# A change to a kernel

A Trainium2 kernel in raw Bass. Each change is traced through the code before it is run; then its result is given, and at the end why.

## The inputs

From the reference program:

~~~python
D_MODEL = 1024
BATCH = 1
SEQ = 256
DEPTH = 2
N_MIXERS = 2
N_HGRN_LAYERS = (DEPTH + 1) // 2
N_DSA_LAYERS = DEPTH // 2
HGRN_EXPAND = 128
HGRN_HEADS = D_MODEL // HGRN_EXPAND
HGRN_DK = HGRN_EXPAND
HGRN_DV = D_MODEL // HGRN_HEADS
HGRN_CHUNK = 32
ATT_HEADS = 16
ATT_HEAD_DIM = D_MODEL // ATT_HEADS
ATT_KV_HEADS = 2
ATT_GROUP = ATT_HEADS // ATT_KV_HEADS
IDX_HEADS = 8
IDX_HEAD_DIM = 64
TOPK_MAX = 256
Q_BLOCK = 128
DSA_SPLITS = (ATT_HEADS * ATT_HEAD_DIM, ATT_KV_HEADS * ATT_HEAD_DIM, ATT_KV_HEADS * ATT_HEAD_DIM,
              IDX_HEADS * IDX_HEAD_DIM, IDX_HEAD_DIM, IDX_HEADS)
DSA_IN_WIDTH = sum(DSA_SPLITS)
REL_BUCKETS = 32
REL_MAX_DIST = 128
D_FF = 2816
CONV_WIDTH = 3
EPS = 1e-6
NEG_BIG = -1e30
TINY = 1e-30
N_EVEN = (DEPTH + 1) // 2
N_ODD = DEPTH // 2
N_NORMS = 6
D_FF_2 = ((8 * D_MODEL // 3 + 127) // 128) * 128
FFN_RES = 0.5
SB_HEADS = 8
SB_HEAD_DIM = 64
SB_WIDTH = SB_HEADS * SB_HEAD_DIM
SB_BLOCK = 128
CONV_CH = D_MODEL // 2
def setup_inputs(seed=0):
    out = dict(first_inputs(seed))
    for name, value in second_inputs(seed + 1).items():
        if name != "x":
            out[name + "_2"] = value
    return out
def setup_inputs(seed=0):
    import zlib
    import numpy as np
    out = dict(_drawn_inputs(seed))
    spreads = {}
    factors = {'gla_b_gate_2': 8.0}
    for name, (base, spread) in spreads.items():
        noise = np.random.default_rng([zlib.crc32(name.encode()), seed]).standard_normal(out[name].shape)
        drawn = base * np.exp(spread * noise) if base else spread * noise
        out[name] = __import__('jax').numpy.asarray(drawn.astype(out[name].dtype))
    for name, factor in factors.items():
        out[name] = (out[name] * factor).astype(out[name].dtype)
    return out
~~~

## The kernel

This version passes the check below. Parts that the changes do not touch are left out, as marked.

~~~python
from contextlib import ExitStack
import math
import numpy as np
import concourse.bass as bass
from concourse import mybir
F32 = mybir.dt.float32
F32R = mybir.dt.float32r
BF16 = mybir.dt.bfloat16
U8 = mybir.dt.uint8
ALU = mybir.AluOpType
ACT = mybir.ActivationFunctionType
AX_X = mybir.AxisListType.X
P = 128
D = 1024
SEQ = 256
NTB = SEQ // P
NK = D // P
FF = 2816
SLAB = 256
NF = FF // SLAB
RING = 4
EPS = 1e-6
# ... lines 23 to 39 left out
IDENT, CAUSAL, STRICT, TRI, ONES, ONEHOT, ZEROS = 0, 128, 256, 384, 512, 640, 1024
CONST_COLS = ZEROS + 512
# ... lines 42 to 65 left out
    def __call__(self, sem, more=1):
        self.n[sem] = self.n.get(sem, 0) + more
        return self.n[sem]
class Uses:
    def __init__(self):
        self.uses = [0] * RING
        self.dmas = [0] * RING
    def take(self, slot, dmas=1):
# ... lines 74 to 77 left out
    def skip(self, slot, n):
        self.uses[slot] += n
        self.dmas[slot] += 16 * n
def build(nc, A, out):
    with ExitStack() as ctx:
        def sb(name, shape, dt=F32):
            return ctx.enter_context(nc.sbuf_tensor(name, shape, dt))
        def sem(name):
            return ctx.enter_context(nc.semaphore(name))
        raw = [sb(f"raw{s}", [P, 2048]) for s in range(RING)]
        w_hi = [sb(f"w_hi{s}", [P, 2048], F32R) for s in range(RING)]
        w_lo = [sb(f"w_lo{s}", [P, 2048], F32R) for s in range(RING)]
# ... lines 90 to 92 left out
        xn = sb("xn", [P, NTB, D])
        g_hi = sb("g_hi", [P, 2, SEQ], F32R)
        g_lo = sb("g_lo", [P, 2, SEQ], F32R)
        const = sb("const", [P, CONST_COLS])
        level_mask = sb("level_mask", [P, len(LEVELS), P], U8)
        cols = sb("cols", [P, 640])
        small = sb("small", [P, 160])
        arena = sb("arena", [P, 16384])
        ps = ctx.enter_context(nc.psum_tensor("ps", [P, 8, 512], F32))
# ... lines 102 to 104 left out
        ssq = small[:, 0:2]
        ms = small[:, 2:4]
        std = small[:, 4:6]
        rstd = small[:, 6:8]
# ... lines 109 to 131 left out
        gain_row = words(15360, 1024)
        bias_x = words(8192, 16 * 256).rearrange("p (h c) -> p h c", h=ATT_HEADS)
        row_of, row_src, n_rows = {}, [], 0
        for name, src in [
            ("attn_norm", A["attn_norm"].rearrange("l (c p) -> (l c) p", p=P)),
            ("ffn_norm", A["ffn_norm"].rearrange("l (c p) -> (l c) p", p=P)),
            ("hgrn_gate_norm", A["hgrn_gate_norm"]),
            ("hgrn_lower_bounds", A["hgrn_lower_bounds"].rearrange("l (c p) -> (l c) p", p=P)),
            ("norm_g_2", A["norm_g_2"].rearrange("l g (c p) -> (l g c) p", p=P)),
# ... lines 141 to 165 left out
        raw_full = [sem(f"raw_full{s}") for s in range(RING)]
        hi_done = [sem(f"hi_done{s}") for s in range(RING)]
        slab_ready = [sem(f"slab_ready{s}") for s in range(RING)]
        slab_used = [sem(f"slab_used{s}") for s in range(RING)]
# ... lines 170 to 176 left out
        h_ready = sem("h_ready")
        rms_sq, rms_ms, rms_std = sem("rms_sq"), sem("rms_ms"), sem("rms_std")
# ... lines 179 to 184 stand in the diff
        silu_done = [sem(f"silu_done{b}") for b in range(2)]
        gt_done = [sem(f"gt_done{b}") for b in range(2)]
        gt_hi = [sem(f"gt_hi{b}") for b in range(2)]
        g_ready = sem("g_ready")
        dve_step = sem("dve_step")
# ... lines 190 to 209 left out
        def row_slab(w, r0):
            return w[bass.ds(r0, SLAB), :].rearrange("(c p) n -> p c n", p=P)
        def raw_cols(s, a=0, n=SLAB):
            return raw[s][:, :].rearrange("p (c n) -> p c n", c=NK)[:, :, a:a + n]
        def raw_rows(s):
            return raw[s][:, :].rearrange("p (c n) -> p c n", c=2)
# ... lines 216 to 218 left out
        FFNS = [ffn_w[0], ffn_w[1], ffn1_w[0], ffn2_w[0], ffn1_w[1], ffn2_w[1]]
# ... lines 220 to 258 left out
        def _(sp):
            ring = Uses()
            def load(slot, pieces):
                u, _ = ring.take(slot, len(pieces))
                sp.wait_ge(slab_ready[slot], u + 1)
                for dst, src in pieces:
                    sp.dma_start(dst, src).then_inc(raw_full[slot], 16)
            def load_four_columns(w, c0, n, stride=RING * SLAB):
                with sp.Fori(0, n) as i:
                    for s in range(RING):
                        sp.wait_ge(slab_ready[s], i + (ring.uses[s] + 1))
                        sp.dma_start(raw_cols(s), col_slab(w, i * stride + (c0 + s * SLAB))).then_inc(raw_full[s], 16)
# ... lines 271 to 275 left out
            def load_ffn(f):
                up, down = FFNS[f]
                load(0, [(raw_cols(0), col_slab(up, 0))])
                load(1, [(raw_cols(1), col_slab(up, FF))])
                with sp.Fori(0, NF - 1) as i:
                    sp.wait_ge(slab_ready[0], i + (ring.uses[0] + 1))
                    sp.dma_start(raw_cols(0), col_slab(up, i * SLAB + SLAB)).then_inc(raw_full[0], 16)
                    sp.wait_ge(slab_ready[1], i + (ring.uses[1] + 1))
                    sp.dma_start(raw_cols(1), col_slab(up, i * SLAB + (FF + SLAB))).then_inc(raw_full[1], 16)
                    sp.wait_ge(slab_ready[2], i + (ring.uses[2] + 1))
# ... lines 286 to 292 stand in the diff
            for s in range(RING):
                load(s, [(raw_cols(s), col_slab(dsa_in, s * SLAB))])
            k0, k1 = (dsa_in[:, DSA_K + 64 * j:DSA_K + 64 * j + 64].rearrange("(c p) n -> p c n", p=P) for j in range(2))
            ki = dsa_in[:, DSA_KI:DSA_KI + 64].rearrange("(c p) n -> p c n", p=P)
            load(0, [(raw_cols(0, 64 * j, 64), k) for j, k in enumerate([k0, k0, k1, k1])])
            load(1, [(raw_cols(1), col_slab(dsa_in, DSA_QI))])
            load(2, [(raw_cols(2), col_slab(dsa_in, DSA_QI + SLAB))])
            load(3, [(raw_cols(3, 0, 64), ki), (raw_cols(3, 64, 64), ki), (raw_cols(3, P, P), col_slab(dsa_in, DSA_V, P))])
# ... lines 301 to 314 left out
            sp.wait_ge(h_ready, 2 * 11)
# ... lines 316 to 318 left out
        def _(pool):
            ring = Uses()
            def low(slot, u):
                pool.wait_ge(hi_done[slot], u + 1)
                pool.tensor_tensor(w_lo[slot][:, :], raw[slot][:, :], w_hi[slot][:, :].bitcast(F32), ALU.subtract)\
                    .then_inc(slab_ready[slot], 1)
            def low_one(slot):
                u, _ = ring.take(slot)
                low(slot, u)
            def low_four(n):
                with pool.Fori(0, n) as i:
                    for s in range(RING):
                        low(s, i + ring.uses[s])
                for s in range(RING):
                    ring.skip(s, n)
            def low_ffn():
# ... lines 335 to 345 stand in the diff
            low_one(0)
            low_four(1)
# ... lines 348 to 350 left out
            low_one(0)
            low_one(1)
# ... lines 353 to 356 left out
            low_one(0)
            low_four(1)
            low_ffn()
        @block.scalar
# ... lines 361 to 366 stand in the diff
                consts += 16
            def link(ins):
                ins.then_inc(act_step, 1)
                act.wait_ge(act_step, want(act_step))
            def high(slot, u, full):
                act.wait_ge(raw_full[slot], full)
                act.wait_ge(slab_used[slot], u + 1)
                act.activation(w_hi[slot][:, :], raw[slot][:, :], ACT.Copy).then_inc(hi_done[slot], 1)
            def high_one(slot, dmas=1):
                high(slot, *ring.take(slot, dmas))
            def high_four(n):
                with act.Fori(0, n) as i:
                    for s in range(RING):
# ... lines 380 to 390 stand in the diff
                        act.wait_ge(turned, want(turned))
# ... lines 392 to 404 stand in the diff
                q0 = f * NF
                def up_done(b, i):
                    if b == 0:
                        act.wait_ge(up_half, i + (q0 + 1))
                    else:
                        act.wait_ge(slab_used[1], i + (b1 - 1 + 2))
                def start_gate(b, i):
                    up_done(b, i)
                    bank = ps[:, 4 + b, :]
# ... lines 414 to 420 left out
                    else:
                        act.activation(ff_s[:, b, :], bank[:, 0:SEQ], ACT.Silu).then_inc(silu_done[b], 1)
                def conv_silu(b, i):
                    act.wait_ge(conv_done[b], i + (f_conv * NF + 1))
                    act.activation(ff_s[:, b, :], ff_c[:, b, 0, :], ACT.Silu).then_inc(silu_done[b], 1)
                def split(b, i):
                    act.wait_ge(gt_done[b], i + (q0 + 2))
                    if b == 0:
# ... lines 429 to 435 stand in the diff
                    if conv:
                        conv_silu(0, i)
                    if not last:
# ... lines 439 to 458 stand in the diff
            for p0, t, k, src in row_src:
                fetch(rows[p0:p0 + k, t, :], src)
            fetch(rel_bias_sb[0:BUCKETS, :], A["rel_bias"])
            high_one(0)
# ... lines 463 to 474 left out
            def linear_attention(H):
                e, cross = la["e"], la["cross"]
                act.wait_ge(la_q, want(la_q))
                act.activation(la["qt"], la["q"], ACT.Copy)
                act.activation(la["kt"], la["k"], ACT.Copy).then_inc(la_init, 1)
                for m in LEVELS + [P]:
                    act.wait_ge(la_diff, want(la_diff))
                    act.activation(e, e, ACT.Exp).then_inc(la_exp, 1)
                act.wait_ge(la_scores, want(la_scores, 8 * (H // 2) + H // 4))
                act.activation(cross[:, 0:H * P], ps[:, 0:H // 4, :].rearrange("p b n -> p (b n)"), ACT.Copy)\
                    .then_inc(la_cross, 1)
                act.wait_ge(la_out, want(la_out))
# ... lines 487 to 489 left out
                act.wait_ge(la_ms, want(la_ms))
                act.activation(head_std[:, 0:2 * H], head_ms[:, 0:2 * H], ACT.Sqrt).then_inc(la_std, 1)
# ... lines 492 to 523 left out
            for tb in range(NTB):
                S = (tb + 1) * P
# ... lines 526 to 532 left out
            def exps(n):
                S = (n // ATT_HEADS + 1) * P
# ... lines 535 to 537 left out
            def copy_turned(n):
                S = (n // ATT_HEADS + 1) * P
# ... lines 540 to 552 left out
            high_one(0)
            high_one(1)
            norm("ffn_norm", 1, 3)
            ffn(True, 1, 1)
            def fetch_gain(src):
                act.dma_start(gain_row, src.unsqueeze(0).broadcast_to([P, D])).then_inc(gain_in, 16)
            def pre(l, g, updates):
                norm("norm_g_2", l * 6 + g, updates)
# ... lines 561 to 568 stand in the diff
                act.wait_ge(h_ready, 2 * updates)
                fetch_gain(A["norm_g_2"][l, 1])
# ... lines 571 to 577 stand in the diff
                high_one(3)
                act.wait_ge(h_ready, 2 * updates)
                fetch_gain(A["norm_g_2"][l, 3])
                if l == 0:
                    hyb = hyb_views()
                    high_four(1)
                    high_one(0)
                    high_one(1)
# ... lines 586 to 611 left out
                    act.activation(ln_std, ln_mv.rearrange("p (b s) -> p b s", s=2)[:, :, 1], ACT.Sqrt).then_inc(cv_std, 1)
# ... lines 613 to 619 left out
                else:
# ... lines 621 to 634 left out
                    link(act.activation(la["e"], la["x"], ACT.Abs))
                    link(act.activation(la["e"], la["e"], ACT.Exp, scale=-1.0))
                    act.activation(la["e"], la["e"], ACT.Ln, bias=1.0).then_inc(gate_ln, 1)
                    linear_attention(GLA_HEADS)
# ... lines 639 to 645 stand in the diff
                fetch_gain(A["norm_g_2"][l, 5])
                ffn(False, 0, 3 + 2 * l)
# ... lines 648 to 654 stand in the diff
            used, want = [0] * RING, Tally()
            def link(ins):
                ins.then_inc(dve_step, 1)
                dve.wait_ge(dve_step, want(dve_step))
            def flat(bank, n=1):
                return ps[:, bank:bank + n, :].rearrange("p b n -> p (b n)")
            def copy_products(n, at, parts=None):
                for j in range(n):
                    s = j % RING
                    used[s] += 1
                    dve.wait_ge(slab_used[s], used[s] + 1)
                    dst, src = arena[:, at + j * 512:at + j * 512 + 512], ps[:, 4 + s, :]
                    if parts is not None:
                        dst, src = dst[0:parts[0], 0:parts[1]], src[0:parts[0], 0:parts[1]]
                    dve.tensor_copy(dst, src).then_inc(proj_free, 1)
            def copy_four(n, at):
                with dve.Fori(0, n) as i:
                    for s in range(RING):
                        dve.wait_ge(slab_used[s], i + (used[s] + 2))
# ... lines 674 to 684 stand in the diff
                        dve.wait_ge(x_hi_done, want(x_hi_done, 2))
# ... lines 686 to 717 stand in the diff
                            def tap(g, k):
                                shift = 2 - k
                                c = i * 2 + (row_of["ffn_conv_w"] + f_conv * 132 + k * 44 + g * 22 + b)
                                dst = ff_c[:, b, g, shift:SEQ]
                                return dve.scalar_tensor_tensor(dst, bank[:, g * SEQ:g * SEQ + SEQ - shift],
                                                                cols[:, bass.ds(c, 1)], dst, ALU.mult, ALU.add)
                            dve.wait_ge(conv_in[b], i + (f_conv * NF + 1))
                            tap(0, 1).then_inc(tap_done[b], 1)
                            tap(1, 1).then_inc(tap_done[b], 1)
                            dve.wait_ge(tap_done[b], i * 2 + (f_conv * NF * 2 + 2))
                            tap(0, 0)
                            tap(1, 0).then_inc(conv_done[b], 1)
                    for b in range(2):
# ... lines 731 to 734 left out
                        dve.tensor_tensor(ff_g[:, b, :], ff_s[:, b, :], up, ALU.mult).then_inc(gt_done[b], 1)
                    for b in range(2):
# ... lines 737 to 744 stand in the diff
                banks = H // 2
                def halves(t, m):
                    v = t.rearrange("p (n two m) -> p n two m", two=2, m=m)
                    return v[:, :, 0, :], v[:, :, 1, :]
                def differences(m):
# ... lines 750 to 753 left out
                    dve.tensor_tensor(e_lo, r, b_lo, ALU.subtract).then_inc(la_diff, 1)
# ... lines 755 to 762 left out
                for n in range(banks):
                    dve.wait_ge(la_scores, want(la_scores))
                    ins = dve.tensor_tensor(by_head(scores, n), by_head(flat(n), 0),
                                            ident.unsqueeze(1).broadcast_to([P, 4, P]), ALU.mult)
                ins.then_inc(la_masked, 1)
                dve.wait_ge(la_init, want(la_init))
                for n, m in enumerate(levels):
                    dve.wait_ge(la_exp, want(la_exp))
                    lo, up = 0, 1
                    dve.tensor_tensor(halves(qt, m)[up], halves(q, m)[up], halves(e, m)[up], ALU.mult)
                    dve.tensor_tensor(halves(kt, m)[lo], halves(k, m)[lo], halves(e, m)[lo], ALU.mult).then_inc(la_factors, 1)
                    if n + 1 < len(levels):
                        dve.wait_ge(la_factors, want(la_factors))
# ... lines 776 to 794 left out
                for tb in range(NTB):
                    for hd in range(H):
                        c = hd * dv
                        ins = dve.scalar_tensor_tensor(
# ... lines 799 to 803 left out
            def low_of_banks(n):
                for b in range(n):
                    dve.wait_ge(x_hi_done, want(x_hi_done))
                    dve.tensor_tensor(x_lo[:, 2 * b:2 * b + 2, :].rearrange("p c t -> p (c t)"), ps[:, 4 + b, :],
                                      x_hi[:, 2 * b:2 * b + 2, :].bitcast(F32).rearrange("p c t -> p (c t)"), ALU.subtract)\
                        .then_inc(x_ready, 1)
            for s in range(RING):
                dve.sem_inc(slab_ready[s], 1)
                dve.sem_inc(slab_used[s], 1)
            for b in range(2):
                dve.sem_inc(gt_done[b], 1)
            dve.sem_inc(proj_free, RING)
# ... lines 816 to 818 left out
            dve.tensor_tensor(lb_a, lb_col, lb_col, ALU.subtract).then_inc(lb_step, 1)
# ... lines 820 to 828 left out
            for hd in range(HG_HEADS):
                f, k = (la[n][:, hd * SEQ:hd * SEQ + SEQ] for n in "fk")
                dve.tensor_scalar(f, f, one_minus_lb[:, hd:hd + 1], lb[:, hd:hd + 1], ALU.mult, ALU.add)
                ins = dve.tensor_scalar(k, k, one_minus_lb[:, hd:hd + 1], None, ALU.mult)
            link(ins)
# ... lines 834 to 836 left out
            dve.tensor_tensor(la["f"], la["f"], la["ln2"], ALU.add).then_inc(la_q, 1)
            dve.wait_ge(la_q, 1)
# ... lines 839 to 848 stand in the diff
            copy_products(1, 4096, (P, 2 * IDX_HEADS))
            dve.wait_ge(proj_free, 4 + 16 + 9)
            dve.tensor_scalar(words(2048, 512), words(2048, 512), 64 ** -0.5, None, ALU.mult).then_inc(at_k, 1)
            link(dve.tensor_scalar(dsa["w_scaled"], dsa["w"], IDX_HEADS ** -0.5 * 64 ** -0.5, None, ALU.mult))
            for tb in range(NTB):
                S = (tb + 1) * P
                score = dsa["score"][:, tb, 0:S]
                diag = dsa["score"][:, tb, S - P:S]
                for hd in range(IDX_HEADS):
# ... lines 858 to 861 left out
                    if hd == 0:
                        dve.tensor_scalar(score, r, w, None, ALU.mult).then_inc(ix_acc, 1)
                    else:
                        dve.wait_ge(ix_acc, n)
                        dve.scalar_tensor_tensor(score, r, w, score, ALU.mult, ALU.add).then_inc(ix_acc, 1)
                dve.wait_ge(ix_acc, n + 1)
                link(dve.tensor_tensor(diag, diag, const[:, CAUSAL:CAUSAL + P], ALU.add))
                rest, src = dsa["rest"][:, 0:S], score
                for _ in range(TOP_K // 8):
                    link(dve.max(top8, src))
                    link(dve.match_replace(rest, top8, src, TAKEN))
                    src = rest
# ... lines 874 to 878 left out
            def logits(n):
                S = (n // ATT_HEADS + 1) * P
                slot = n % 4
# ... lines 882 to 886 left out
                dve.tensor_scalar(att_neg[:, slot:slot + 1], att_max[:, slot:slot + 1], -1.0, None, ALU.mult).then_inc(at_max, 1)
            def normalise(n):
                S = (n // ATT_HEADS + 1) * P
                slot = n % 4
                dve.wait_ge(at_exp, n + 1)
                link(dve.reciprocal(att_inv[:, slot:slot + 1], att_sum[:, slot:slot + 1]))
                a = dsa["a"][:, slot, 0:S]
                dve.tensor_scalar(a, a, att_inv[:, slot:slot + 1], None, ALU.mult).then_inc(at_p, 1)
            for n in range(UNITS + 1):
                if n < UNITS:
                    logits(n)
                if n >= 1:
# ... lines 899 to 912 stand in the diff
                ffn(False, 0, 2 + 2 * l)
                add_normed_product(True)
                norm("norm_g_2", l * 6 + 2)
                if l == 0:
# ... lines 917 to 922 left out
                    dve.tensor_scalar(hyb["k_all"], hyb["k_all"], 64 ** -0.5, None, ALU.mult).then_inc(sb_k, 1)
# ... lines 924 to 928 left out
                    def convolve(n):
                        for _ in range(n):
# ... lines 931 to 933 left out
                            src, dst, w = hyb["pad"][:, c, k:k + SEQ], hyb["co"][:, c, :], col("conv_dw_w_2", k * 4 + c)
                            if k == 0:
                                dve.tensor_scalar(dst, src, w, col("conv_dw_b_2", c), ALU.mult, ALU.add).then_inc(cv_tap, 1)
                            else:
                                dve.wait_ge(cv_tap, want(cv_tap))
                                dve.scalar_tensor_tensor(dst, src, w, dst, ALU.mult, ALU.add).then_inc(cv_tap, 1)
# ... lines 940 to 962 left out
                    for tb in range(NTB):
                        dve.tensor_scalar(xn[:, tb, 0:512], ps[:, 6 + tb, :], ln_mv[:, 2 * tb:2 * tb + 1], ln_rstd[:, tb:tb + 1],
                                          ALU.subtract, ALU.mult).then_inc(cv_norm, 1)
                    for c in range(4):
                        dve.wait_ge(x_hi_done, want(x_hi_done))
                        dve.tensor_tensor(x_lo[:, 4 + c, :], hyb["cs"][:, c, :], x_hi[:, 4 + c, :].bitcast(F32), ALU.subtract)\
                            .then_inc(x_ready, 1)
                else:
# ... lines 971 to 975 left out
                    dve.tensor_scalar(la["q"], la["q"], P ** -0.5, None, ALU.mult).then_inc(la_q, 1)
# ... lines 977 to 986 left out
        def _(pe):
            used, want = [0] * RING, Tally()
            products = 0
            def three(out_ap, a, b, start, stop):
                (a_hi, a_lo), (b_hi, b_lo) = a, b
                pe.matmul(out_ap, a_hi, b_hi, start=start, stop=False, skip_group_check=True)
                pe.matmul(out_ap, a_hi, b_lo, start=False, stop=False, skip_group_check=True)
                return pe.matmul(out_ap, a_lo, b_hi, start=False, stop=stop, skip_group_check=True)
            def weights(s, a, n):
# ... lines 996 to 1003 stand in the diff
                for tb in range(NTB):
                    for k in range(NK):
# ... lines 1006 to 1023 stand in the diff
            def project(how, s):
                nonlocal products
                pe.wait_ge(slab_ready[s], used[s] + 2)
                pe.wait_ge(proj_free, products + 1)
# ... lines 1028 to 1033 stand in the diff
                if from_banks:
                    pe.wait_ge(xn_ready, want(xn_ready, NTB))
                for tb in range(NTB):
                    if not from_banks:
                        pe.wait_ge(xn_ready, want(xn_ready))
                    for c in range(NK):
                        at = c % 2 * SEQ + tb * P
                        ins = pe.transpose(ps[:, 4 + c // 2, at:at + P], xn[:, tb, c * P:c * P + P], ident)
                        if tb == NTB - 1 and c % 2 == 1:
                            ins.then_inc(turned, 1)
# ... lines 1044 to 1088 stand in the diff
                    ins = pe.matmul(ps[:, n // 4, n % 4 * P:n % 4 * P + P], k, q, start=True, stop=True, skip_group_check=True)
                    if n % 4 == 3:
                        ins.then_inc(la_scores, 1)
# ... lines 1092 to 1094 left out
                pe.wait_ge(la_q, want(la_q))
                block_scores(la["k"], la["q"])
                for m in LEVELS:
                    pe.wait_ge(la_factors, want(la_factors))
                    pe.wait_ge(la_masked, want(la_masked))
                    block_scores(la["kt"], la["qt"])
                pe.wait_ge(la_factors, want(la_factors))
                pe.wait_ge(la_masked, want(la_masked))
# ... lines 1103 to 1105 left out
                pe.wait_ge(la_cross, want(la_cross))
# ... lines 1107 to 1120 left out
                k = min(P, n_rows - t * P)
                ins = pe.transpose(ps[:, t // 4, t % 4 * P:t % 4 * P + k], rows[0:k, t, :], ident[0:k, 0:k])
            ins.then_inc(rows_turned, 1)
# ... lines 1124 to 1131 stand in the diff
            turn(from_banks=True)
            x_split()
            project_out()
# ... lines 1135 to 1142 stand in the diff
                features(s, 4 + s, 0, P, 0)
                return tokens(s, 4 + s, P, P, SEQ)
# ... lines 1145 to 1148 left out
            for tb in range(NTB):
                S = (tb + 1) * P
# ... lines 1151 to 1160 left out
            pe.wait_ge(ix_relu, NTB * IDX_HEADS)
            def queries_keys(n):
                tb, hd = divmod(n, ATT_HEADS)
                S = (tb + 1) * P
# ... lines 1165 to 1197 left out
            x_split(4)
            project_out()
            turn()
            ffn(1)
            for l in range(2):
# ... lines 1203 to 1212 stand in the diff
                    def stick_logits(hd):
                        a, c = hd % 2 * 64, hd // 2
                        q, k = hyb["q"][a:a + 64, c, :], hyb["k"][a:a + 64, c, :]
                        bank = ps[:, hd % 4, :]
                        if hd >= 4:
                            pe.wait_ge(sb_w, hd - 3)
                        pe.matmul(bank[:, 0:SEQ], k[:, 0:P], q, start=True, stop=False, skip_group_check=True)
                        pe.matmul(bank[:, SEQ:SEQ + P], k[:, P:SEQ], q[:, P:SEQ], start=False, stop=False, skip_group_check=True)
# ... lines 1221 to 1224 left out
                    def stick_rest(hd):
                        pe.wait_ge(sb_sp, hd + 1)
                        bank, sp_ = ps[:, hd % 4, :], hyb["sp"][:, hd % 2, :]
# ... lines 1228 to 1254 left out
                    pe.wait_ge(cv_norm, NTB)
                    for c in range(4):
                        for tb in range(NTB):
                            at = c % 2 * SEQ + tb * P
                            ins = pe.transpose(ps[:, 2 + c // 2, at:at + P], xn[:, tb, c * P:c * P + P], ident)
                        if c % 2 == 1:
                            ins.then_inc(cv_back, 1)
# ... lines 1262 to 1268 stand in the diff
                    pe.wait_ge(proj_free, 4 + 16 + 9 + 10 + 13)
                    for c in range(4):
# ... lines 1271 to 1274 left out
                    linear_attention(la, GLA_HEADS, SLAB)
# ... lines 1276 to 1299 left out
~~~

## The check

Each version is built for the chip and then run in the instruction-level simulator with its race detector on. The run must end, and the outputs must be finite and agree with the reference within bounds. A version can fail by a data race, a semaphore race, a deadlock, NaN or inf, wrong values, a read of memory that it has not written, or a refusal by the build. The simulator fills memory that was never written with NaN and refuses most reads of bytes that still belong to an earlier tile. The race detector takes semaphore waits and drains, with what follows from them, as order. Queue order serves between TensorE's matmuls and transposes, except in the row-tile case below; on another engine it does not order a compute instruction's write after an earlier compute instruction's read, whatever the distance. It also counts as data races, when nothing orders them, two engines on one PSUM bank and 32-partition quadrant, reads included; two matmuls from different row tiles of one tiling mode into one bank and quadrant; and two Pool instructions in which different Q7 cores both read or both write the same 16 partitions, the cores being counted from each operand's start partition. A wait on an engine's compute instruction covers its earlier compute instructions. Most reads of SBUF or PSUM bytes last written under another tensor's name are refused, padding included.

## Change 1, to the kernel above

~~~diff
--- before.py
+++ after.py
@@ -179,6 +179,7 @@
         xn_ready, turned, x_hi_done, x_ready = sem("xn_ready"), sem("turned"), sem("x_hi_done"), sem("x_ready")
         proj_free = sem("proj_free")
         up_half = sem("up_half")
+        half_done = sem("half_done")
         conv_in = [sem(f"conv_in{b}") for b in range(2)]
         tap_done = [sem(f"tap_done{b}") for b in range(2)]
         conv_done = [sem(f"conv_done{b}") for b in range(2)]
@@ -286,7 +287,7 @@
                     sp.dma_start(raw_rows(2), row_slab(down, i * SLAB)).then_inc(raw_full[2], 16)
                 for s in range(3):
                     ring.skip(s, NF - 1)
-                load(2, [(raw_rows(2), row_slab(down, (NF - 1) * SLAB))])
+                load(3, [(raw_rows(3), row_slab(down, (NF - 1) * SLAB))])
             load_four_columns(hgrn_in, 0, 4)
             load_out(hgrn_out)
             load_ffn(0)
@@ -335,11 +336,11 @@
                 low_one(0)
                 low_one(1)
                 with pool.Fori(0, NF - 1) as i:
-                    for s in range(3):
+                    for s in range(2):
                         low(s, i + ring.uses[s])
                 for s in range(3):
                     ring.skip(s, NF - 1)
-                low_one(2)
+                low_one(3)
             low_four(5)
             low_ffn()
             low_four(2)
@@ -361,6 +362,7 @@
         def _(act):
             ring, want = Uses(), Tally()
             consts = 0
+            products_done = 4 + 0
             def fetch(dst, src):
                 nonlocal consts
                 act.dma_start(dst, src).then_inc(const_in, 16)
@@ -380,11 +382,15 @@
                         high(s, i + ring.uses[s], i * 16 + (ring.dmas[s] + 16))
                 for s in range(RING):
                     ring.skip(s, n)
-            def rms(src):
+            def rms(src, ready):
+                act.activation(small[:, 152:153], const[:, ZEROS:ZEROS + 1], ACT.Sqrt)
                 for tb in range(NTB):
+                    ready(tb)
                     act.activation(xn[:, tb, :], src(tb), ACT.Square, accum_out=ssq[:, tb:tb + 1]).then_inc(rms_sq, 1)
-                act.wait_ge(rms_ms, want(rms_ms))
-                act.activation(std, ms, ACT.Sqrt).then_inc(rms_std, 1)
+                    act.wait_ge(rms_ms, want(rms_ms))
+                    act.activation(std[:, tb:tb + 1], ms[:, tb:tb + 1], ACT.Sqrt).then_inc(rms_std, 1)
+            def rms_residual(updates):
+                rms(lambda tb: h[:, tb, :], lambda tb: act.wait_ge(h_ready, 2 * updates - 1 + tb) if updates else None)
             def split_turned(gains):
                 for c in range(NK):
                     if c % 2 == 0:
@@ -392,13 +398,17 @@
                     act.activation(x_hi[:, c, :], ps[:, 4 + c // 2, c % 2 * SEQ:c % 2 * SEQ + SEQ], ACT.Copy,
                                    scale=gains[c]).then_inc(x_hi_done, 1)
             def norm(name, i, updates):
-                if updates:
-                    act.wait_ge(h_ready, 2 * updates)
-                rms(lambda tb: h[:, tb, :])
+                rms_residual(updates)
                 split_turned([col(name, i * NK + c) for c in range(NK)])
-            def rms_product(slot):
-                act.wait_ge(slab_used[slot], ring.uses[slot] + 1)
-                rms(lambda tb: ps[:, 2 * tb:2 * tb + 2, :].rearrange("p b n -> p (b n)"))
+            def product_done(tb):
+                if tb == 0:
+                    act.wait_ge(half_done, products_done + 1)
+                else:
+                    act.wait_ge(slab_used[3], ring.uses[3] + 1)
+            def rms_product():
+                nonlocal products_done
+                rms(lambda tb: ps[:, 2 * tb:2 * tb + 2, :].rearrange("p b n -> p (b n)"), product_done)
+                products_done += 1
             def ffn(conv, f_conv, f):
                 b0, b1, b2 = ring.uses[0], ring.uses[1], ring.uses[2]
                 m0, m1, m2 = ring.dmas[0], ring.dmas[1], ring.dmas[2]
@@ -429,7 +439,9 @@
                         act.wait_ge(slab_used[2], i + (b2 + 1))
                     act.activation(g_hi[:, b, :], ff_g[:, b, :], ACT.Copy).then_inc(gt_hi[b], 1)
                 def body(i, last):
-                    if not last:
+                    if last:
+                        high_one(3)
+                    else:
                         high(0, i + b0, i * 16 + (m0 + 16))
                     start_gate(0, i)
                     start_gate(1, i)
@@ -439,20 +451,15 @@
                         high(1, i + b1, i * 16 + (m1 + 16))
                     if conv:
                         conv_silu(1, i)
+                    split(0, i)
+                    split(1, i)
                     if not last:
-                        split(0, i)
-                        split(1, i)
                         high(2, i + b2, i * 16 + (m2 + 16))
-                    else:
-                        high(2, i + b2, i * 16 + (m2 + 16))
-                        split(0, i)
-                        split(1, i)
                 with act.Fori(0, NF - 1) as i:
                     body(i, False)
                 body(NF - 1, True)
-                ring.skip(0, NF - 1)
-                ring.skip(1, NF - 1)
-                ring.skip(2, NF)
+                for s in range(3):
+                    ring.skip(s, NF - 1)
             fetch(h[:, :, :], A["x"][0].rearrange("(b p) d -> p b d", p=P))
             fetch(const[:, :], A["shape_const"])
             fetch(masks_in, A["level_masks"])
@@ -561,8 +568,7 @@
             high_one(0)
             high_one(1)
             fetch_gain(A["final_norm"])
-            act.wait_ge(h_ready, 2 * 4)
-            rms(lambda tb: h[:, tb, :])
+            rms_residual(4)
             updates = 5
             for l in range(2):
                 pre(l, 0, updates)
@@ -571,7 +577,7 @@
                 ffn(False, 0, 2 + 2 * l)
                 high_one(0)
                 high_one(1)
-                rms_product(2)
+                rms_product()
                 updates += 1
                 pre(l, 2, updates)
                 high_one(2)
@@ -639,7 +645,7 @@
                     split_turned([col("gla_norm_g_2", c % 2) for c in range(NK)])
                 high_one(0)
                 high_one(1)
-                rms_product(3)
+                rms_product()
                 updates += 1
                 pre(l, 4, updates)
                 act.wait_ge(h_ready, 2 * updates)
@@ -648,7 +654,7 @@
                 if l == 0:
                     high_one(0)
                     high_one(1)
-                rms_product(2)
+                rms_product()
                 updates += 1
         @block.vector
         def _(dve):
@@ -674,11 +680,15 @@
                         dve.tensor_copy(arena[:, bass.ds(i * 2048 + (at + s * 512), 512)], ps[:, 4 + s, :]).then_inc(proj_free, 1)
                 for s in range(RING):
                     used[s] += n
-            def inverse_rms(width):
-                dve.wait_ge(rms_sq, want(rms_sq, NTB))
-                dve.tensor_scalar(ms, ssq, 1.0 / width, EPS, ALU.mult, ALU.add).then_inc(rms_ms, 1)
+            def inverse_rms(tb, half=False):
+                one = slice(tb, tb + 1)
+                dve.wait_ge(rms_sq, want(rms_sq))
+                dve.tensor_scalar(ms[:, one], ssq[:, one], 1.0 / D, EPS, ALU.mult, ALU.add).then_inc(rms_ms, 1)
                 dve.wait_ge(rms_std, want(rms_std))
-                link(dve.reciprocal(rstd, std))
+                link(dve.reciprocal(rstd[:, one], std[:, one]))
+                if half:
+                    link(dve.tensor_scalar(rstd[:, one], rstd[:, one], 0.5, None, ALU.mult))
+                return rstd[:, one]
             def split_turned(gains):
                 for c in range(NK):
                     if c % 2 == 0:
@@ -686,32 +696,32 @@
                     dve.scalar_tensor_tensor(x_lo[:, c, :], ps[:, 4 + c // 2, c % 2 * SEQ:c % 2 * SEQ + SEQ], gains[c],
                                              x_hi[:, c, :].bitcast(F32), ALU.mult, ALU.subtract).then_inc(x_ready, 1)
             def norm(name, i):
-                inverse_rms(D)
                 for tb in range(NTB):
-                    dve.tensor_scalar(xn[:, tb, :], h[:, tb, :], rstd[:, tb:tb + 1], None, ALU.mult).then_inc(xn_ready, 1)
+                    r = inverse_rms(tb)
+                    dve.tensor_scalar(xn[:, tb, :], h[:, tb, :], r, None, ALU.mult).then_inc(xn_ready, 1)
                 split_turned([col(name, i * NK + c) for c in range(NK)])
-            def add_product(slot):
-                dve.wait_ge(slab_used[slot], used[slot] + 1)
+            def product_done(tb):
+                if tb == 0:
+                    dve.wait_ge(half_done, want(half_done))
+                else:
+                    dve.wait_ge(slab_used[3], used[3] + 1)
+            def add_product():
                 for tb in range(NTB):
+                    product_done(tb)
                     dve.tensor_tensor(h[:, tb, :], h[:, tb, :], flat(2 * tb, 2), ALU.add).then_inc(h_ready, 1)
             def add_normed_product(half):
-                inverse_rms(D)
-                if half:
-                    link(dve.tensor_scalar(rstd, rstd, 0.5, None, ALU.mult))
+                want(half_done)
                 dve.wait_ge(gain_in, want(gain_in, 16))
                 for tb in range(NTB):
-                    dve.scalar_tensor_tensor(xn[:, tb, :], flat(2 * tb, 2), rstd[:, tb:tb + 1], gain_row, ALU.mult, ALU.mult)\
-                        .then_inc(dve_step, 1)
-                n = want(dve_step, NTB)
-                for tb in range(NTB):
-                    dve.wait_ge(dve_step, n - 1 + tb)
+                    r = inverse_rms(tb, half)
+                    link(dve.scalar_tensor_tensor(xn[:, tb, :], flat(2 * tb, 2), r, gain_row, ALU.mult, ALU.mult))
                     dve.tensor_tensor(h[:, tb, :], h[:, tb, :], xn[:, tb, :], ALU.add).then_inc(h_ready, 1)
             def out_used():
                 for s in range(RING):
                     used[s] += 1
             def ffn(conv, f_conv, f):
                 q0 = f * NF
-                with dve.Fori(0, NF) as i:
+                def body(i, last):
                     if conv:
                         for b in range(2):
                             bank = ps[:, 4 + b, :]
@@ -737,8 +747,17 @@
                         dve.wait_ge(gt_hi[b], i + (q0 + 1))
                         dve.tensor_tensor(g_lo[:, b, :], ff_g[:, b, :], g_hi[:, b, :].bitcast(F32), ALU.subtract)\
                             .then_inc(g_ready, 1)
-                for s in range(3):
-                    used[s] += NF
+                    if not last:
+                        dve.wait_ge(hi_done[2], i + (used[2] + 1))
+                        dve.tensor_tensor(w_lo[2][:, :], raw[2][:, :], w_hi[2][:, :].bitcast(F32), ALU.subtract)\
+                            .then_inc(slab_ready[2], 1)
+                with dve.Fori(0, NF - 1) as i:
+                    body(i, False)
+                body(NF - 1, True)
+                used[0] += NF
+                used[1] += NF
+                used[2] += NF - 1
+                used[3] += 1
             def linear_attention(la, H, dv, gains):
                 q, k, qt, kt, b, e = la["q"], la["k"], la["qt"], la["kt"], la["b"], la["e"]
                 scores = la["scores"]
@@ -839,10 +858,10 @@
             dve.wait_ge(bias_out, 16)
             linear_attention(la, HG_HEADS, P, [col("hgrn_gate_norm")] * NK)
             out_used()
-            add_product(3)
+            add_product()
             norm("ffn_norm", 0)
             ffn(True, 0, 0)
-            add_product(2)
+            add_product()
             norm("attn_norm", 1)
             dsa = dsa_views()
             copy_products(8, 0)
@@ -899,14 +918,14 @@
                     normalise(n - 1)
             low_of_banks(4)
             out_used()
-            add_product(3)
+            add_product()
             norm("ffn_norm", 1)
             ffn(True, 1, 1)
-            add_product(2)
-            inverse_rms(D)
+            add_product()
             dve.wait_ge(gain_in, want(gain_in, 16))
             for tb in range(NTB):
-                dve.scalar_tensor_tensor(h[:, tb, :], h[:, tb, :], rstd[:, tb:tb + 1], gain_row, ALU.mult, ALU.mult)\
+                r = inverse_rms(tb)
+                dve.scalar_tensor_tensor(h[:, tb, :], h[:, tb, :], r, gain_row, ALU.mult, ALU.mult)\
                     .then_inc(h_ready, 1)
             for l in range(2):
                 norm("norm_g_2", l * 6)
@@ -996,8 +1015,10 @@
                 return w_hi[s][:, a:a + n], w_lo[s][:, a:a + n]
             def acts(k, a=0, n=SEQ):
                 return x_hi[:, k, a:a + n], x_lo[:, k, a:a + n]
-            def features(s, bank, a, n, at):
+            def features(s, bank, a, n, at, fresh=None):
                 for k in range(NK):
+                    if fresh is not None:
+                        pe.wait_ge(x_ready, fresh + k + 1)
                     ins = three(ps[0:n, bank, at:at + SEQ], weights(s, k * SLAB + a, n), acts(k), k == 0, k == NK - 1)
                 return ins
             def tokens(s, bank, a, n, at):
@@ -1006,18 +1027,18 @@
                         ins = three(ps[:, bank, at + tb * n:at + tb * n + n], acts(k, tb * P, P), weights(s, k * SLAB + a, n),
                                     k == 0, k == NK - 1)
                 return ins
-            def feature_slab(s):
-                features(s, 4 + s, 0, P, 0)
+            def feature_slab(s, fresh=None):
+                features(s, 4 + s, 0, P, 0, fresh)
                 return features(s, 4 + s, P, P, SEQ)
             def token_slab(s):
                 return tokens(s, 4 + s, 0, SLAB, 0)
-            def project_four(how, n):
+            def project_four(how, n, fresh=None):
                 nonlocal products
                 with pe.Fori(0, n) as i:
                     for s in range(RING):
                         pe.wait_ge(slab_ready[s], i + (used[s] + 2))
                         pe.wait_ge(proj_free, i * RING + (products + s + 1))
-                        how(s).then_inc(slab_used[s], 1)
+                        (how(s) if s or fresh is None else how(s, fresh)).then_inc(slab_used[s], 1)
                 for s in range(RING):
                     used[s] += n
                 products += n * RING
@@ -1028,6 +1049,8 @@
                 how(s).then_inc(slab_used[s], 1)
                 used[s] += 1
                 products += 1
+            def x_new():
+                return want(x_ready, NK) - NK
             def x_split(n=NK):
                 pe.wait_ge(x_ready, want(x_ready, n))
             def turn(from_banks=False):
@@ -1044,45 +1067,51 @@
             def project_out():
                 for s in range(RING):
                     pe.wait_ge(slab_ready[s], used[s] + 2)
-                    for kk in range(2):
-                        k = 2 * s + kk
-                        for tb in range(NTB):
+                    for tb in range(NTB):
+                        for kk in range(2):
+                            k = 2 * s + kk
                             for half in range(2):
                                 ins = three(ps[:, 2 * tb + half, :], acts(k, tb * P, P), weights(s, kk * D + half * 512, 512),
                                             k == 0, k == NK - 1)
+                        if s == RING - 1 and tb == 0:
+                            ins.then_inc(half_done, 1)
                     ins.then_inc(slab_used[s], 1)
                     used[s] += 1
             def ffn(f):
                 q0 = f * NF
-                x_split()
                 z = zeros.bitcast(BF16)
                 for bank in range(4):
                     pe.matmul(ps[:, bank, :], z[:, 0:P], z[:, 0:512], start=True, stop=False, skip_group_check=True)
                 def up(i, ahead):
                     pe.wait_ge(slab_ready[0], i + (used[0] + 2 + ahead))
+                    fresh = None if ahead else x_new()
                     for b in range(2):
                         pe.wait_ge(gt_done[b], i + (q0 + 1 + ahead))
-                        ins = features(0, 4 + b, b * P, P, 0)
+                        ins = features(0, 4 + b, b * P, P, 0, fresh)
                     ins.then_inc(slab_used[0], 1)
                     pe.wait_ge(slab_ready[1], i + (used[1] + 2 + ahead))
                     features(1, 4, 0, P, SEQ).then_inc(up_half, 1)
                     features(1, 5, P, P, SEQ).then_inc(slab_used[1], 1)
-                def down(i):
-                    pe.wait_ge(slab_ready[2], i + (used[2] + 2))
+                def down(s, u, i, last):
+                    pe.wait_ge(slab_ready[s], u + 2)
                     pe.wait_ge(g_ready, i * 2 + (2 * q0 + 2))
-                    for b in range(2):
-                        for tb in range(NTB):
+                    for tb in range(NTB):
+                        for b in range(2):
                             for half in range(2):
                                 a = (g_hi[:, b, tb * P:tb * P + P], g_lo[:, b, tb * P:tb * P + P])
-                                ins = three(ps[:, 2 * tb + half, :], a, weights(2, b * D + half * 512, 512), False, False)
-                    ins.then_inc(slab_used[2], 1)
+                                ins = three(ps[:, 2 * tb + half, :], a, weights(s, b * D + half * 512, 512), False, last and b == 1)
+                        if last and tb == 0:
+                            ins.then_inc(half_done, 1)
+                    ins.then_inc(slab_used[s], 1)
                 up(0, 0)
                 with pe.Fori(0, NF - 1) as i:
                     up(i, 1)
-                    down(i)
-                down(NF - 1)
-                for s in range(3):
-                    used[s] += NF
+                    down(2, i + used[2], i, False)
+                down(3, used[3], NF - 1, True)
+                used[0] += NF
+                used[1] += NF
+                used[2] += NF - 1
+                used[3] += 1
             def linear_attention(la, H, dv):
                 banks = H // 2
                 def scores(n, k, q):
@@ -1124,8 +1153,7 @@
             pe.matmul(ps[0:ATT_HEADS, 2, 0:DISTS], rel_bias_sb[0:BUCKETS, :], const[0:BUCKETS, ONEHOT:ONEHOT + DISTS],
                       start=True, stop=True).then_inc(bias_vec_done, 1)
             turn()
-            x_split()
-            project_four(feature_slab, 2)
+            project_four(feature_slab, 2, x_new())
             project_four(token_slab, 2)
             la = hgrn_views()
             linear_attention(la, HG_HEADS, P)
@@ -1135,8 +1163,7 @@
             turn()
             ffn(0)
             turn()
-            x_split()
-            project_four(feature_slab, 1)
+            project_four(feature_slab, 1, x_new())
             for s in range(3):
                 project(feature_slab, s)
             def index_keys_and_values(s):
@@ -1203,10 +1230,9 @@
                 turn()
                 ffn(2 + 2 * l)
                 turn()
-                x_split()
                 if l == 0:
                     hyb = hyb_views()
-                    project_four(feature_slab, 2)
+                    project_four(feature_slab, 2, x_new())
                     project(token_slab, 0)
                     project(token_slab, 1)
                     pe.wait_ge(sb_k, 1)
@@ -1262,7 +1288,7 @@
                     x_split(6)
                 else:
                     la = gla_views()
-                    project_four(feature_slab, 1)
+                    project_four(feature_slab, 1, x_new())
                     project_four(token_slab, 2)
                     project(lambda s: features(s, 4 + s, 0, GATE_RANK, 0), 0)
                     pe.wait_ge(gate_in, 16)
~~~

### Trace

1. Hunks in order.
- Semaphore `half_done` is added.
- SP: the last down slab of each FFN goes to ring slot 3 instead of slot 2.
- Pool: `low_ffn` covers slots 0 and 1 in its loop, then slot 3.
- ACT: `products_done = 4` is added. `rms` works per token block, with a dummy Sqrt into `small[:, 152:153]`. `rms_residual` and `product_done` are new.
- ACT `ffn`: `high_one(3)` opens the last trip, the splits come before `high(2)`, and the skips change.
- ACT callers of `rms` and `rms_product` follow.
- DVE: `inverse_rms(tb, half)`, `norm`, `add_product` and `add_normed_product` work per block.
- DVE `ffn`: computes `w_lo[2]` and increments `slab_ready[2]`; the last trip is peeled.
- DVE callers follow.
- PE: `features`, `feature_slab` and `project_four` take `fresh`, with waits on `x_ready` per k.
- PE: `x_new` is added, `project_out` and `down` put tb outside, and the last down uses slot 3.
- PE: `x_split()` is removed at the head of `ffn` and before feature `project_four` calls.

2. Slot 3 as the last down slab. SP does `load(3, ...)` after its loop and waits `slab_ready[3]` at `u + 1`, which is the low half of the previous use. ACT `high_one(3)` waits `raw_full[3]` and `slab_used[3]`, Pool does `low_one(3)`, and PE does `down(3, used[3], ...)`. Could `high_one(3)` at the head of trip 10 stall SP? SP's trip i=9 waits for slot 0's low of use 9 and slot 2's low of an earlier use. ACT issued those highs in trips up to 9, so no cycle forms. Counts per FFN are 11 uses of slot 0, 11 of slot 1, 10 of slot 2 and 1 of slot 3 on SP (`ring.skip(s, NF - 1)` plus one load each on 0 and 1). PE and DVE add NF, NF, NF-1, 1. ACT skips 10 on slots 0, 1 and 2, with `high_one(3)`. Its slots 0 and 1 get their first use from `high_one(0)` and `high_one(1)` outside `ffn`, so 11 again. The counts agree.

3. `slab_ready[2]` now has two incrementing engines. Can a Pool increment stand in for a DVE one? Pool's next `low(2, u)` waits `hi_done[2]` at u+1. ACT's high before that waits `slab_used[2]` at u+1, and PE raises it only after waiting for the DVE increment of use u-1. The increments are chained, so no wait is met by the wrong one. DVE's `hi_done[2]` wait at `i + used[2] + 1` is met by ACT's `high(2)` in the same trip, and that high needs only PE's `down` of trip i-1. The operands of the new DVE subtract are whole SBUF tensors from partition 0, which is legal. `w_lo[2]` is rewritten only after `down(i-1)`, through the same chain.

4. `g_hi` and `g_lo` across FFNs. The last down now signals `slab_used[3]`, while ACT's `split` at trip 0 waits `slab_used[2]`. Does the next FFN overwrite `g_hi` under the old down? In between, DVE's `product_done(1)`, or ACT's in `rms_product`, waits `slab_used[3]`, and the residual norm waits `h_ready`. The old down has ended by then.

5. `half_done`. PE increments once per `project_out` and once per `ffn`. Before ACT's first `rms_product` there are four (HGRN out, FFN 0, attention out, FFN 1), so the wait for 5 fits `products_done + 1`. DVE takes `want(half_done)` in the first four adds and once in each `add_normed_product`. At `half_done` banks 0 and 1 have received their last matmul, and PE continues in banks 2 and 3. In `project_out` the s=3, tb=0 matmuls precede all tb=1 matmuls of that slab. ACT and DVE read banks 0 and 1, then wait `slab_used[3]` before banks 2 and 3 (DVE's normed product has that order through `rms_sq`). No bank is shared here.

6. Zeroing matmuls into banks 0 to 3 in `ffn`, with `x_split()` removed. PE's `turn()` waits for both `xn_ready` counts. DVE raises those after its own reads of banks 0 to 3, and after ACT's Squares through `rms_sq`. Covered.

7. The per-k waits. `x_new` returns the `x_ready` total before the current split, 0 at the first call. `features` waits `fresh + k + 1`, and k=0 then issues `three(ps[0:n, bank, at:at + SEQ], ...)`. For `project_four(feature_slab, 2, x_new())` slot 0 writes bank 4 + 0 = 4, at 0, columns 0 to 255. Who still uses bank 4 at `x_ready` = 1?

8. DVE `split_turned` reads `ps[:, 4 + c // 2, c % 2 * SEQ:...]`: c=0 reads bank 4 columns 0 to 255, c=1 reads bank 4 columns 256 to 511, c=2 and c=3 read bank 5, c=7 reads bank 7. ACT has the same layout. DVE waits for two `x_hi_done` increments at even c, so ACT's reads for c=0 and c=1 both precede `x_ready` = 1. ACT is closed for bank 4.

9. DVE c=1 is different. The c=0 instruction raises `x_ready` to 1, and the c=1 instruction then reads bank 4 on its own. PE's k=0 matmuls wait only for 1 and write bank 4 in all four quadrants. Only k=1 waits for 2. Does another PE wait cover DVE c=1? `slab_ready[0]` comes from Pool's weight low. `proj_free` starts at RING = 4, so PE's wait for 1 is met from the start. Neither follows c=1. Before the change, `x_split()` waited for all eight.

10. A middle and a last place: k=2 waits for c=2, and by then c=1 is done. By k=7 all reads are done, so banks 5, 6 and 7 are safe. Only k=0 against DVE c=1 is open. The same holds in `ffn`'s `up(0, 0)`: `features(0, 4, 0, P, 0, fresh)` writes bank 4 after `gt_done`, which the previous FFN or the initial increment has already met.

11. Do disjoint columns help? The Trainium skill's PSUM page states that TensorE writes and VectorE reads of one bank and quadrant collide whichever columns they touch, and that the guard must be by bank and quadrant. The check counts the same pair as a data race.

12. Weighing. The ring counts, `half_done` and the two incrementers of `slab_ready[2]` all close. The bank 4 conflict is unordered on every schedule from the first feature projection (HGRN) onward, and it repeats at each FFN. The forecast is a data race found at that first projection: PE's k=0 matmul into bank 4 against DVE's c=1 read of bank 4.

Verdict before the run: it fails with a data race (chance of passing: 4 in 100).

### Result

The version failed with a data race.

~~~text
PsumBankConflict: PSUM bank conflict (core 0): PE WRITE(ps) and the earlier DVE READ(ps) both use PSUM bank 4, partitions 0-31, and nothing orders them: the earlier instruction is DVE instruction #14 and engine PE is only synchronized with DVE instructions through #13.
Prior Instruction I-2192 : DVE TensorScalarPtr out=[dt.float32r@x_lo_set+256:[[2048, 128], [1, 256]]] in=[dt.float32@ps_set+2304:[[4096, 128], [1, 256]], dt.float32@cols_set+1:[[640, 128], [1, 1]], dt.float32@x_hi_set+256:[[2048, 128], [1, 256]]] op0=AluOpType.mult reverse0=False op1=AluOpType.subtract reverse1=False apply_transpose=False is_tensor_scalar_addr=False is_scalar_tensor_tensor=True is_tensor_tensor_scan=False negate_second_output=False  update:S[x_ready]++1
Current Instruction I-4138 :  PE Matmult wait:S[x_ready]>=1 out=[dt.float32@ps_set+2048:[[4096, 128], [1, 256]]] in=[dt.float32r@x_hi_set:[[2048, 128], [1, 256]], dt.float32r@w_hi0_set:[[2048, 128], [1, 128]]] start_tensor_calc=True stop_tensor_calc=False tile_size=(128, 128) tile_position=(0, 0) 
~~~

## Trying a fix

Steps 9 and 10 found this fault. The current Matmult waits for `x_ready` at 1 and writes `ps_set+2048`, bank 4; the earlier DVE instruction #14 is c=1, reading `ps_set+2304`, while PE knows DVE only through #13. The k=0 wait must reach `fresh + 2`.

~~~diff
--- before.py
+++ after.py
@@ -1019,5 +1019,5 @@
                 for k in range(NK):
                     if fresh is not None:
-                        pe.wait_ge(x_ready, fresh + k + 1)
+                        pe.wait_ge(x_ready, fresh + max(k + 1, 2))
                     ins = three(ps[0:n, bank, at:at + SEQ], weights(s, k * SLAB + a, n), acts(k), k == 0, k == NK - 1)
                 return ins
~~~

Waiting for two at k=0 puts both DVE reads of bank 4, and the ACT reads before them, ahead of the first matmul. Bank 5 is first written after k=7 has waited for eight. The same line serves every `project_four` and each `up(0, 0)`. No total changes and DVE needs nothing from PE for c=1, so no deadlock follows. The main risk is a hidden fault in the per-block norms or the left-out use of `small`. Chance of passing: 87 in 100.

The patched version passed the check.

The run confirms that one more counted increment at k=0 closes the fault, and shows no second one, though the patched version was not run on a chip. The patch cures it, giving up only the overlap of the k=0 matmuls with DVE's c=1 read. One phrase is false: "serves every `project_four`". Calls with `token_slab` go through `tokens`, which has no such wait. No printed place needs the same mend.

## Why change 1 failed

The rule that decides the case comes from the Trainium skill's PSUM page: accesses of two engines to one bank and quadrant must be ordered, whatever the columns. Before the change, `x_split()` waited for all eight `x_ready` increments, so each DVE read of banks 4 to 7 had ended. By that page, a write and a read that overlap so on a chip raise `PSUM_COLLISION`, and the read mostly gets wrong data. No chip run is shown.

The trace in hindsight. The forecast was right, by the reported cause. Steps 7 to 9 decided it and hold, with step 11 for the bank rule. Step 3 is too narrow at "that high needs only PE's `down` of trip i-1": `high` also waits for `raw_full[slot]`, and on ACT it comes after the splits, which wait for `gt_done`. The verdict does not rest on it. Steps 2 to 6 rest partly on left-out lines (`take`, the attention code); the passing run of the patched version shows no fault in them under the simulator.

To carry over. When a full wait before matmuls is split into per-chunk waits, check whether the output bank is still being read by the later chunks' producers, counting by bank and quadrant and not by columns.
